# A change to a kernel

A Trainium2 kernel in raw Bass. Each change is traced through the code before it is run; then its result is given, and at the end why.

## The inputs

From the reference program:

~~~python
D_MODEL = 1024
BATCH = 1
SEQ = 512
DEPTH = 1
CHUNK = 64
N_META = 16
EPS = 1e-6
D_MIX = D_MODEL
M_HEADS = 4
M_HEAD_DIM = (D_MIX // 2) // M_HEADS
M_WIDTH = M_HEADS * M_HEAD_DIM
CONV_W = 4
F_HEADS = 8
F_HEAD_DIM = (D_MIX - M_WIDTH) // F_HEADS
F_WIDTH = F_HEADS * F_HEAD_DIM
Q_BLOCK = 128
PROJ_SIZES = (M_WIDTH, M_WIDTH, M_WIDTH, M_WIDTH, M_HEADS, M_HEADS, F_WIDTH, F_WIDTH, F_WIDTH, F_HEADS)
PROJ_DIM = 4 * M_WIDTH + 2 * M_HEADS + 3 * F_WIDTH + F_HEADS
PEER_HEADS = 8
N_KEYS = 128
N_EXPERTS = N_KEYS * N_KEYS
PEER_TOPK = 16
PEER_QDIM = 256
PEER_HALF = PEER_QDIM // 2
PEER_TOKEN_BLOCK = 128
D_FF = 2816
FOURIER_GROUPS = 8
FOURIER_GROUP_DIM = 64
D_FOURIER = FOURIER_GROUPS * FOURIER_GROUP_DIM
D_SCONV = 512
SCONV_WIDTH = 3
DN_HEADS = 4
DN_HEAD_DIM = 128
D_DN = DN_HEADS * DN_HEAD_DIM
DN_CONV_WIDTH = 3
N_BRANCH = 3
PROJ_SIZES_2 = (D_FOURIER, 3 * D_SCONV, 3 * D_DN, D_DN, 2 * DN_HEADS, 2 * DN_HEADS, N_BRANCH * D_MODEL)
def setup_inputs(seed=0):
    out = dict(first_inputs(seed))
    for name, value in second_inputs(seed + 1).items():
        if name != "x":
            out[name + "_2"] = value
    return out
def setup_inputs(seed=0):
    import zlib
    import numpy as np
    out = dict(_drawn_inputs(seed))
    spreads = {}
    factors = {'b_igate': 8.0,
     'm_out_norm': 4.64,
     'f_q_norm': 8.0,
     'f_k_norm': 8.0,
     'norm_ffn': 5.503,
     'dn_norm_2': 4.165}
    for name, (base, spread) in spreads.items():
        noise = np.random.default_rng([zlib.crc32(name.encode()), seed]).standard_normal(out[name].shape)
        drawn = base * np.exp(spread * noise) if base else spread * noise
        out[name] = __import__('jax').numpy.asarray(drawn.astype(out[name].dtype))
    for name, factor in factors.items():
        out[name] = (out[name] * factor).astype(out[name].dtype)
    return out
~~~

## The kernel

This version passes the check below. Parts that the changes do not touch are left out, as marked.

~~~python
from contextlib import ExitStack
import numpy as np
import concourse.bass as bass
from concourse import mybir
ALU = mybir.AluOpType
ACT = mybir.ActivationFunctionType
AX = mybir.AxisListType
F32 = mybir.dt.float32
F32R = mybir.dt.float32r
U32 = mybir.dt.uint32
P = 128
D = 1024
# ... lines 13 to 21 left out
PH, NK, TOPK = 8, 128, 16
# ... lines 23 to 27 left out
FLOWS = [(0, 0, 8), (0, 1, 3), (1, 0, 0), (1, 1, 6)]
SUB = 16
# ... lines 30 to 35 left out
def const_tables():
# ... lines 37 to 39 left out
    c["ident"] = np.eye(P)
# ... lines 41 to 49 left out
    c["sub"] = (i[:, None] // SUB == i[None, :] // SUB)
# ... lines 51 to 75 left out
for _k, _n in [("ident", P), ("ones", P), ("pick_pair", 32), ("pick_all", 32), ("pick_eight", 56), ("below", P), ("above", P), ("strict_f", P),
# ... lines 77 to 89 left out
class Steps:
    def __init__(self, sem, names, looped=False):
        self.sem, self.names, self.looped = sem, list(names), looped
        self.index = {n: i for i, n in enumerate(self.names)}
        assert len(self.index) == len(self.names)
    def at(self, eng, name, turn=0):
        v = turn * len(self.names) + (self.index[name] + (1 if self.looped else 0))
# ... lines 97 to 158 left out
class Tokens:
# ... lines 160 to 167 left out
    def banks(self, e, bank):
        return e.ps[:, bank, :] if self.kept else e.ps[:, bank:bank + 2, 0:HL]
# ... lines 170 to 174 left out
def tile_matmuls(nc, e, wt, k, blocks, rhs, bank, off=0, tokens=None, ready=None, own=False):
    tokens = tokens or EVERY
    for c in range(blocks):
# ... lines 178 to 180 left out
        for j, (part, lhsT) in enumerate(((0, wt.h), (1, wt.h), (0, wt.l))):
            for hf, cut in tokens.own_parts if own else tokens.parts:
                mm = nc.tensor.matmul(e.ps[:, bank + hf, 0:tokens.width], lhsT[:, wt.slot(k), col],
# ... lines 184 to 188 left out
class Queries:
# ... lines 190 to 208 left out
    def lo(self, dve, k):
        e, w = self.e, self.w
        high, low = self.weights(k)
        dve.wait_ge(e.hi_done, w.base + k + 1)
        self.nc.vector.tensor_tensor(low, e.ring[:, w.ring(k), 0:D], high.bitcast(F32),
# ... lines 214 to 224 left out
    def pe(self, pe):
        nc, e, n = self.nc, self.e, self.N
        def block(k, c):
            high, low = self.weights(k)
            hn = self.out.hn
            for j, (part, lhsT) in enumerate(((0, high), (1, high), (0, low))):
# ... lines 231 to 249 left out
        keep_warm(self.nc, e, 7, 8)
# ... lines 251 to 274 left out
        e, V, n, nb = self.e, self.nc.vector, self.N, T // P
# ... lines 276 to 283 left out
            for b in range(nb):
                mx = V.max(val[:, b, j, 0:8], s[:, b])
            mx.then_inc(ranked, 1)
            dve.wait_ge(ranked, 2 * j + 1)
            for b in range(nb):
                V.max_index(idx[:, b, j, 0:8], val[:, b, j, 0:8], s[:, b])
            for b in range(nb):
                drop = V.match_replace(left[:, b], val[:, b, j, 0:8], s[:, b], -3.0e38)
            drop.then_inc(dropped, 1)
            dve.wait_ge(dropped, j + 1)
            for b in range(nb):
                mx = V.max(val[:, b, j, 8:16], left[:, b])
            mx.then_inc(ranked, 1)
            dve.wait_ge(ranked, 2 * j + 2)
            for b in range(nb):
                mx = V.max_index(idx[:, b, j, 8:16], val[:, b, j, 8:16], left[:, b])
        mx.then_inc(ranked, 1)
        dve.wait_ge(ranked, 2 * n + 1)
    def pool(self, pool):
        pass
CA = 4
CB = TOPK // (CA + 1) + 1
NCAND = CA * TOPK + (TOPK - CA) * CB
LOG_TOPK, LOG_CB = TOPK.bit_length() - 1, CB.bit_length() - 1
DT = T - P
OWN = T // P - 1
RANKED = [OWN, *range(OWN)]
GT = 4
GB = 16
GR = 8
BK = GB // GT
NBLK = DT // GB
BATCHES = DT // GT
LOOP = 12
AHEAD, SPREAD, REST = 48, 72, 8
GQ, GP = 8, 4
NSLOT = PH * TOPK
BY_POOL, TURN = 40, 44
EXPS = (14, 23, 31, 39)
FIRST_FETCHES, TABLE_AT = (15, 19, 23, 27, 31, 35), NK - 7
def batches_of(n):
    j = n - AHEAD
    if not 0 <= j < SPREAD:
        return range(0)
    return range(j + (j + 2) // 3, j + 1 + (j + 3) // 3)
def dots_before(n):
# ... lines 330 to 337 stand in the diff
    return min(NSLOT, max(0, g - 2) + max(0, g // 16))
def mixes_of(g):
    return range(mixes_before(g), mixes_before(g + 1))
class Programs:
    def __init__(self, sp, pe, act, dve, pool):
        self.sp, self.pe, self.act, self.dve, self.pool = sp, pe, act, dve, pool
def phase_peer(nc, e, nxt, x, wt, spare, val, idx, idxf, k, tb, mb, own):
    V, A_, M = nc.vector, nc.scalar.activation, nc.tensor.matmul
    name = "w_uv"
    base, c = e.base[name], e.c
    nb = T // P
    gelu_done, spilled = e.sem("gelu_done"), [e.sem(f"spilled{s}") for s in range(SLOTS)]
    expd, turned = e.sem("gates_exp"), e.sem("gates_turned")
    hot, hot_act = e.sem("hot"), e.sem("hot_act")
    outer, stored, saved = e.sem("outer"), e.sem("stored"), [e.sem(f"saved{x}") for x in range(2)]
    g_in, gel_in = [e.sem(f"g_in{p}") for p in range(2)], [e.sem(f"gel_in{p}") for p in range(SLOTS)]
    weighed, rounded, ready, mixed = (e.sem(n) for n in ("weighed", "w_rounded", "w_ready", "mixed"))
    mine = Steps(e.sem("own"), ["turn", "left", "right", "row_id", "offset", "to_int", "gelu", "gate", "done"])
    rows_in, rows_used = [e.sem(f"rows_in{i}") for i in range(len(own.rows))], e.sem("rows_used")
    st = Steps(e.sem("topk"), ["cand", "max1", "idx1", "drop", "max2", "idx2", "split", "cvt", "change", "choose",
                               "ranks", "eq", "mul", "red"])
    soft = Steps(e.sem("gated"), ["sum", "recip", "scale"])
    order = list(range(2, DC)) + [0, 1]
    units, unit_in = e.sq, mb.gel
    uh, ul = ([w[:, 0], w[:, 1], third] for w, third in zip(wt, spare))
    def ring(n):
        return (base + n) % SLOTS
    def slot(n):
        return (2, (base + 1) % 2, base % 2)[n % 3]
    def hi(act, n):
        act.wait_ge(e.slot_full[ring(n)], 16 * ((base + n) // SLOTS + 1))
        act.wait_ge(e.tiles_used, base + n + 2)
        A_(uh[slot(n)], e.ring[:, ring(n), 0:D], ACT.Copy).then_inc(e.hi_done, 1)
    def lo(eng, ops, n):
        eng.wait_ge(e.hi_done, base + n + 1)
        ops.tensor_tensor(ul[slot(n)], e.ring[:, ring(n), 0:D], uh[slot(n)].bitcast(F32),
                          ALU.subtract).then_inc(e.lo_done, 1)
    def sp_program(sp):
        stream(e, sp, name, nxt)
    def pe_program(pe):
        pe.sem_inc(gelu_done, 2)
        pe.sem_inc(outer, GR)
        def own_columns():
            for ch in range(DC):
                for part in range(2):
                    mm = M(e.ps[:, 2 + ch // 4, ch % 4 * P:(ch % 4 + 1) * P], x[part][:, ch, DT:T].bitcast(F32), c["ident"],
# ... lines 384 to 391 left out
                           start=(ch == 0 and j == 0), stop=(ch == DC - 1 and j == 2))
            mm.then_inc(e.tiles_used, 1)
        def outers(it, m):
            per, r = LOOP * BATCHES // SPREAD, m % GR
            pe.wait_ge(hot, it * per + (m + 1))
            if r % 2:
                pe.wait_ge(hot_act, it * per + (m + 1))
            pe.wait_ge(stored, it * per + (m + 1))
            for t in range(GT):
                mm = M(e.ps[:, 4 + m % 4, t * P:(t + 1) * P], tb.cols[:, r, t], tb.rows[:, r, t])
            mm.then_inc(outer, 1)
        def mix(it, g, first=False, last=False):
            pe.wait_ge(e.lo_done, it * LOOP + (base + NK + g + 1))
            pe.wait_ge(ready, it * LOOP + (g + 1))
            for o in order:
                if first and o == 4:
                    pe.wait_ge(stored, BATCHES + 4)
                if first and o == 0:
                    pe.wait_ge(gelu_done, NK + 2)
                col = slice(o * P, (o + 1) * P)
                n = slot(NK + g)
                for j, (v, w) in enumerate(((uh, mb.wh), (uh, mb.wl), (ul, mb.wh))):
                    mm = M(e.ps[:, o, 0:DT], v[n][:, col], w[:, g % 2], start=(first and j == 0),
                           stop=(last and j == 2))
                if last:
                    pe.wait_ge(rows_used, 2 * NSLOT)
                    M(e.ps[:, o, DT:T], own.acc[:, o], c["ident"]).then_inc(mixed, 1)
            if not last:
                mm.then_inc(e.tiles_used, 1)
        own_columns()
        with pe.Fori(0, AHEAD // LOOP - 1) as it:
            for n in range(LOOP):
                hidden(it, n)
        for n in range(AHEAD - LOOP, TURN):
            hidden(0, n)
        soft.at(pe, "sum", nb)
        for b in range(OWN):
            for j, y in enumerate((k.row, k.col, k.gate)):
                mm = nc.tensor.transpose(e.ps[:, 4 + b, j * P:(j + 1) * P], y[:, b].rearrange("p h r -> p (h r)"),
                                         c["ident"])
            mm.then_inc(turned, 1)
        for n in range(TURN, AHEAD):
            hidden(0, n)
        with pe.Fori(0, SPREAD // LOOP) as it:
            for n in range(AHEAD, AHEAD + LOOP):
                hidden(it, n)
                for m in batches_of(n):
# ... lines 439 to 444 stand in the diff
            for g in range(4, 4 + LOOP):
                mix(it, g)
        for g in range(NK - 4, NK):
            mix(0, g, last=(g == NK - 1))
        pe.wait_ge(mixed, DC)
        pe.sem_inc(e.tiles_used, 1)
    def act_program(act):
        for s in range(SLOTS):
            act.sem_inc(spilled[s], 16)
        for s in range(2):
            act.sem_inc(saved[s], 16)
        act.sem_inc(stored, 4)
        def gelu(n):
            act.wait_ge(e.tiles_used, base + n + 5)
            act.wait_ge(spilled[n % SLOTS], 16 * (n // SLOTS + 1))
            A_(units[:, n % SLOTS, 0:DT], e.ps[:, n % 2, 0:DT], ACT.Gelu).then_inc(gelu_done, 1)
        def spill(n):
            act.wait_ge(gelu_done, n + 3)
            act.dma_start(e.htab[n], units[:, n % SLOTS, 0:DT]).then_inc(spilled[n % SLOTS], 16)
        def columns(m):
            act.wait_ge(outer, m + 1)
            for t in range(GT):
                off = A_(tb.cols[:, m % GR, t], c["iota"], ACT.Abs, bias=e.colT[:, m * GT + t:m * GT + t + 1], scale=-1.0)
            off.then_inc(hot_act, 1)
            act.wait_ge(hot_act, m)
            A_(tb.cols[:, m % GR], tb.cols[:, m % GR], ACT.Relu, bias=e.one, scale=-1.0).then_inc(hot_act, 1)
        def evac(m):
            blk = m // BK
            if m % BK == 0:
                act.wait_ge(saved[blk % 2], 16 * (blk // 2 + 1))
            act.wait_ge(outer, m + GR + 1)
            t0 = (m % BK) * GT
            A_(tb.table[:, blk % 2].rearrange("p i t -> p t i")[:, t0:t0 + GT, :],
               e.ps[:, 4 + m % 4, :].rearrange("p (t i) -> p t i", t=GT), ACT.Copy).then_inc(stored, 1)
            if m % BK == BK - 1:
                act.wait_ge(stored, m + 5)
                act.dma_start(e.gtab[blk], tb.table[:, blk % 2].rearrange("p i t -> p (i t)")).then_inc(saved[blk % 2], 16)
        def round_w(g):
            act.wait_ge(weighed, g + 1)
            act.wait_ge(e.tiles_used, base + NK + g + 3)
            A_(mb.wh[:, g % 2], unit_in[:, g % SLOTS], ACT.Copy).then_inc(rounded, 1)
        def load_units(g):
            act.wait_ge(spilled[g % SLOTS], 16 * (g // SLOTS + 2))
            act.dma_start(unit_in[:, g % SLOTS], e.htab[g]).then_inc(gel_in[g % SLOTS], 16)
        hi(act, 1)
        mine.at(act, "left")
        for i in range(2):
            A_(own.x[:, 4 * i:4 * i + 4], e.ps[:, 2 + i, :].rearrange("p (c t) -> p c t", c=4), ACT.Copy).then_inc(mine.sem, 1)
        for n in range(NK):
# ... lines 494 to 497 left out
            if n in EXPS:
                turn = EXPS.index(n)
# ... lines 500 to 511 left out
            for m in batches_of(n):
                evac(m)
                if m % 2 and m + GR < BATCHES:
                    columns(m + GR)
            if n == TABLE_AT + 1:
                act.wait_ge(outer, BATCHES + GR)
# ... lines 518 to 523 left out
        act.wait_ge(rows_used, NSLOT)
# ... lines 525 to 533 left out
    def pool_program(pool):
        pool.wait_ge(e.lo_done, base)
        u_rows, v_rows = e.w["u_rows"], e.w[name].rearrange("k p d -> (k p) d")
        def fetch(s):
            part, i = divmod(s, NSLOT)
# ... lines 539 to 549 left out
        for n in range(BY_POOL):
# ... lines 551 to 553 left out
            if n in FIRST_FETCHES:
                fetch(FIRST_FETCHES.index(n))
        for n in range(BY_POOL - 1, NK):
            for s in dots_of(n - 1):
                fetch(s + len(own.rows))
            if n == TABLE_AT:
                pool.wait_ge(outer, BATCHES + GR)
# ... lines 561 to 568 left out
        for g in range(NK):
            for s in mixes_of(g - 1):
                if s + len(own.rows) < NSLOT:
                    fetch(NSLOT + s + len(own.rows))
# ... lines 573 to 576 left out
    def dve_program(dve):
# ... lines 578 to 686 left out
        def add(s):
            y, w = block(NSLOT + s), own.dots[:, s:s + 1]
# ... lines 689 to 691 left out
            else:
                dve.wait_ge(rows_used, NSLOT + s)
# ... lines 694 to 708 left out
        for n in range(BY_POOL - 2, NK):
# ... lines 710 to 712 left out
            if n == AHEAD - 1:
                dve.wait_ge(turned, 2 * OWN)
            for m in batches_of(n + 1):
# ... lines 716 to 735 left out
class Front:
    def __init__(self, nc, e, tag, gain, hn, tokens):
        self.nc, self.e, self.gain, self.hn, self.tk, self.cut = nc, e, gain, hn, tokens, tokens.cols
        self.own = tokens.own
        self.by_act, self.by_dve, self.total = e.sem(f"{tag}_by_act"), e.sem(f"{tag}_by_dve"), e.sem(f"{tag}_total")
        self.squares, self.rooted = DC, 2 * DC + 1
        self.sums, self.scaled = DC, 2 * DC
    def act_split(self, first=0, last=DC):
        for c in range(first, last):
            self.nc.scalar.activation(self.hn[0][:, c, self.own], self.e.h[:, c, self.cut], ACT.Copy,
                                      scale=self.gain[:, c:c + 1]).then_inc(self.by_act, 1)
    def act_squares(self, act):
        e = self.e
        for c in range(DC):
            if c >= 4:
                act.wait_ge(self.by_dve, self.sums + max(1, c - 4))
            self.nc.scalar.activation(e.sq[:, c % 4, self.cut], e.h[:, c, self.cut],
                                      ACT.Square).then_inc(self.by_act, 1)
    def act_root(self, act):
        act.wait_ge(self.total, 1)
        self.nc.scalar.activation(self.tk.view(self.e.r0), self.tk.banks(self.e, 6), ACT.Sqrt, bias=self.e.eps,
                                  scale=1.0 / D).then_inc(self.by_act, 1)
    def dve_split(self, dve):
        for c in range(DC):
            dve.wait_ge(self.by_act, c + 1)
            self.nc.vector.scalar_tensor_tensor(
                out=self.hn[1][:, c, self.own], in0=self.e.h[:, c, self.cut], scalar=self.gain[:, c:c + 1],
                in1=self.hn[0][:, c, self.own].bitcast(F32), op0=ALU.mult, op1=ALU.subtract).then_inc(self.by_dve, 1)
    def dve_sums(self, dve):
        e, cut = self.e, self.cut
        for c in range(1, DC):
            dve.wait_ge(self.by_act, self.squares + c + 1)
            if c > 1:
                dve.wait_ge(self.by_dve, self.sums + c - 1)
            self.nc.vector.tensor_tensor(e.r1[:, cut], e.sq[:, 0, cut] if c == 1 else e.r1[:, cut], e.sq[:, c % 4, cut],
                                         ALU.add).then_inc(self.by_dve, 1)
    def dve_scale(self, dve):
        e, cut = self.e, self.cut
        dve.wait_ge(self.by_act, self.rooted)
        self.nc.vector.reciprocal(e.r1[:, cut], e.r0[:, cut]).then_inc(self.by_dve, 1)
        dve.wait_ge(self.by_dve, self.scaled)
    def pe_ready(self, pe):
        def ready(c):
            pe.wait_ge(self.by_dve, c + 1)
        return ready
    def pe_rooted(self, pe):
        pe.wait_ge(self.by_act, self.rooted)
# ... lines 783 to 791 stand in the diff
    return mm
class Close:
    def __init__(self, nc, e, tag, gain, y, tail, tokens, bank=0, split=True):
        self.nc, self.e, self.gain, self.y, self.tk, self.cut = nc, e, gain, y, tokens, tokens.cols
        self.bank, (self.bias, self.by) = bank, (e.eps4, 4.0 / D) if tail == 0.5 else (e.eps, 1.0 / D)
        self.by_act, self.summed, self.total = e.sem(f"{tag}_by_act"), e.sem(f"{tag}_summed"), e.sem(f"{tag}_total")
        self.by_dve, self.unfolded = e.sem(f"{tag}_by_dve"), e.sem(f"{tag}_unfolded")
        self.added = e.sem(f"{tag}_added") if split else None
        self.moved = e.sem(f"{tag}_moved") if split and not tokens.kept else None
        self.odd_done = None
        self.fold = len(tokens.parts) * tokens.width // 4
        self.root, self.inverse = e.r1[:, 0:self.fold], e.r1[:, self.fold:2 * self.fold]
    def act_table(self, act):
        self.nc.scalar.activation(self.e.spare, self.e.one, ACT.Sqrt)
    def act_square(self, act, c):
        if c >= 2:
            act.wait_ge(self.summed, max(1, c - 2))
        self.nc.scalar.activation(self.e.sq[:, c % 2, self.cut], self.y[:, c, self.cut],
                                  ACT.Square).then_inc(self.by_act, 1)
    def act_root(self, act):
        act.wait_ge(self.total, 1)
        self.nc.scalar.activation(self.root, self.e.ps[:, self.bank, 0:self.fold], ACT.Sqrt, bias=self.bias,
                                  scale=self.by).then_inc(self.by_act, 1)
    def pool_sums(self, pool):
        e, cut = self.e, self.cut
        for c in range(1, DC - 1):
            pool.wait_ge(self.by_act, c + 1)
            if c > 1:
                pool.wait_ge(self.summed, c - 1)
            self.nc.gpsimd.tensor_tensor(e.r0[:, cut], e.sq[:, 0, cut] if c == 1 else e.r0[:, cut],
                                         e.sq[:, c % 2, cut], ALU.add).then_inc(self.summed, 1)
    def pe_total(self, pe):
        e, M, w = self.e, self.nc.tensor.matmul, self.fold
        def folded_sum(src, first):
            for q in range(4):
                at = self.cut.start + q * w
                mm = M(e.ps[32 * q:32 * q + 32, self.bank, 0:w], e.c["ones"][:, 0:32], src[:, at:at + w], start=first,
                       stop=not first)
            return mm
        pe.wait_ge(self.summed, DC - 2)
        folded_sum(e.r0, True)
        keep_warm(self.nc, e, self.bank + 1, 3)
        pe.wait_ge(self.by_act, DC)
        folded_sum(e.sq[:, (DC - 1) % 2], False).then_inc(self.total, 1)
        keep_warm(self.nc, e, self.bank + 1, 5)
        pe.wait_ge(self.by_dve, 1)
        for q in range(4):
            row, at = e.c["ident"][:, 32 * q:32 * q + 1].broadcast_to([P, P]), q * w % self.tk.width
            mm = M(e.ps[:, self.bank + 1 + q * w // self.tk.width, at:at + w], row, self.inverse)
# ... lines 841 to 844 left out
    def dve_scale(self, dve):
        dve.wait_ge(self.unfolded, 1)
        return self.tk.banks(self.e, self.bank + 1)
    def places(self):
        step, free = len(self.tk.parts), 4 // len(self.tk.parts)
        return [(c, 4 + i % free * step, i + 1 - free) for i, c in enumerate(range(0, DC, 2))]
    def pe_add(self, pe):
        M, e = self.nc.tensor.matmul, self.e
        for c, bank, left in self.places():
            if left > 0:
                pe.wait_ge(self.moved, left)
            for hf, part in self.tk.parts:
                M(e.ps[:, bank + hf, 0:self.tk.width], e.c["ident"], e.h[:, c, part], start=True, stop=False)
            pe.wait_ge(self.by_dve, c + 2)
            for hf, part in self.tk.parts:
                mm = M(e.ps[:, bank + hf, 0:self.tk.width], e.c["ident"], self.y[:, c, part], start=False, stop=True)
            mm.then_inc(self.added, 1)
    def act_move(self, act):
        for i, (c, bank, _) in enumerate(self.places()):
            act.wait_ge(self.added, i + 1)
            ins = self.nc.scalar.activation(self.tk.view(self.e.h[:, c]), self.tk.banks(self.e, bank), ACT.Copy)
# ... lines 866 to 868 left out
        e, cut, V, view = self.e, self.cut, self.nc.vector, self.tk.view
# ... lines 870 to 896 left out
class Ffn:
# ... lines 898 to 936 left out
    def pe(self, pe):
        nc, e, tk = self.nc, self.e, self.tk
        pe.sem_inc(self.taken, SLOTS)
        keep_warm(nc, e, 0, 12)
# ... lines 941 to 993 left out
        e, tk, V = self.e, self.tk, self.nc.vector
# ... lines 995 to 1025 left out
    def pool(self, pool):
        pool.sem_inc(self.g_lo, 2)
        def low(it, j, p):
            pool.wait_ge(self.g_hi, it * 2 + (p + 1))
            self.nc.gpsimd.tensor_tensor(
                self.g[1][:, it * 2 + j, self.own], self.prod[:, j % 2, self.cut],
                self.g[0][:, it * 2 + j, self.own].bitcast(F32), ALU.subtract).then_inc(self.g_lo, 1)
        for s in (0, 2):
            with pool.Fori(0, self.n[s] // 4) as it:
                for j in range(2):
                    low(it, j, self.pairs[s] + j)
# ... lines 1037 to 1069 left out
class Mixer:
# ... lines 1071 to 1097 left out
    def bank(self, n):
# ... lines 1099 to 1107 left out
    def pe(self, pe):
        nc, e, b = self.nc, self.e, self.b
        M = nc.tensor.matmul
        at = slice(SPREAD_AT, SPREAD_AT + 16)
# ... lines 1112 to 1161 left out
        keep_warm(nc, e, 0, 12)
        for n, (w, k) in enumerate(self.tiles):
            p, before = self.bank(n)
# ... lines 1165 to 1191 left out
        p, before = self.bank(len(self.tiles))
        pe.wait_ge(self.taken, before + 1)
        keep_warm(nc, e, 2 * p, 6)
# ... lines 1195 to 1197 left out
        at = slice(SPREAD_AT, SPREAD_AT + 16)
# ... lines 1199 to 1282 left out
    def dve(self, dve):
        nc, e, b = self.nc, self.e, self.b
        V = nc.vector
        at = slice(SPREAD_AT, SPREAD_AT + 16)
        r, cut = e.r1, KEPT.cols
        step, tap = Tally(dve, self.sconv_step), Tally(dve, self.tap)
# ... lines 1289 to 1359 left out
        def evac(n):
            w, k = self.tiles[n]
            w.computed(dve, 0, k)
            z = 2 * self.bank(n)[0]
# ... lines 1364 to 1432 left out
class Inner:
    CONV, FQ, V, MO, N = 1, 9, 17, 25, 29
# ... lines 1435 to 1446 left out
    def bank(self, n):
# ... lines 1448 to 1464 left out
    def pe(self, pe):
        nc, e, g, st = self.nc, self.e, self.g, self.st
        M = nc.tensor.matmul
        at = slice(SPREAD_AT, SPREAD_AT + 16)
# ... lines 1469 to 1499 left out
        def turn(j):
# ... lines 1501 to 1503 left out
            for b, (t0, rows) in enumerate(TB):
                o = e.ps[0:rows, 4 + b // 4, b % 4 * P:b % 4 * P + P]
                mm = nc.tensor.transpose(o, e.sq[:, j % 2, t0:t0 + rows], e.c["ident"])
            mm.then_inc(self.turned, 1)
        for n in range(self.N):
            p, before = self.bank(n)
# ... lines 1510 to 1533 left out
        at, cut = slice(SPREAD_AT, SPREAD_AT + 16), KEPT.cols
# ... lines 1535 to 1582 left out
    def dve(self, dve):
        nc, e, g, st = self.nc, self.e, self.g, self.st
        V = nc.vector
        at, cut, r = slice(SPREAD_AT, SPREAD_AT + 16), KEPT.cols, e.r1
# ... lines 1587 to 1593 left out
        def evac(n):
            self.w.computed(dve, 0, n)
            z = 2 * self.bank(n)[0]
# ... lines 1597 to 1690 left out
class Heads:
# ... lines 1692 to 1695 left out
    def __init__(self, nc, e, g, z, qz, vm, vf, a, masks, inner):
# ... lines 1697 to 1701 left out
        self.guard, self.den, self.ss, self.t, self.rec = (a.take(4, MH) for _ in range(5))
# ... lines 1703 to 1708 left out
    def orders(self):
        pe, act, dve = [("guard",)], [], []
        for h in range(MH):
# ... lines 1712 to 1714 left out
            act += [("nm", h)] + [("guard",)] * (h == 0) + [("exp", h, 4), ("exp", h, 0)]
# ... lines 1716 to 1745 left out
    def after_act(self, eng, *step):
        eng.wait_ge(self.by_act, self.act_at[step])
    def after_dve(self, eng, *step):
        eng.wait_ge(self.by_dve, self.dve_at[step])
    def weights(self, h, b):
        return self.pt[0:TB[b][1], h % 2, self.AT[b]:self.AT[b] + self.WIDTH[b]]
    def sums(self, h):
        return self.e.ps[:, 4 + 2 * (h % 2):6 + 2 * (h % 2), 0:2 * (P + 1)].rearrange("p x (b c) -> p x b c", b=2)
    def pair(self, n):
        return n if n < 12 else 12 + (n - 12) // 2
    def place(self, n):
        hs, b = self.items[n]
        t0 = TB[b][0]
        return hs, b, t0, [(n % 2) * 1024 + i * WIDE + (WIDE - t0 if t0 + P > WIDE else 0) for i in range(len(hs))]
    def row(self, n, i):
        return self.fp[:, n % 2, i * self.ROW:i * self.ROW + self.place(n)[2] + P]
    def turned(self, n):
        hs, b = self.items[n]
        step, heads = (T if b else T // 2) if len(hs) == 2 else 2 * T, len(hs)
        x = self.e.psf[:, 2048:2048 + heads * step].rearrange("p (i c) -> p i c", i=heads)
        y = self.fpT[:, n % 2].rearrange("p (i c) -> p i c", i=heads)
        return x, y
    def sp(self, sp):
        pass
    def pe(self, pe):
        nc, e, g, z = self.nc, self.e, self.g, self.z
        M, TR, ps, psf, ident = nc.tensor.matmul, nc.tensor.transpose, e.ps, e.psf, e.c["ident"]
        q, k = z[:, 0:4], z[:, 4:8]
        for step in self.pe_order:
            what = step[0]
            if what == "guard":
                pe.wait_ge(self.inner.silu, 8)
                pe.wait_ge(self.inner.vt_out, 8)
                pe.wait_ge(self.inner.taken, self.inner.N)
                for b in range(4):
                    t = slice(TB[b][0], TB[b][0] + P)
                    M(ps[:, 3, 4 * b:4 * b + 4], g.rmax[:, t], e.c["bc_nm"][0:4, 0:4 * P:P], start=True, stop=False)
                    mm = M(ps[:, 3, 4 * b:4 * b + 4], g.cum[:, t], e.c["sel_nf"][0:16], start=False, stop=True)
            elif what == "nm":
                h = step[1]
                if h:
                    self.after_act(pe, "nm", h - 1)
                mm = M(ps[:, 2, :], e.c["bc_nm"][0:4, h * P:(h + 1) * P], g.rmax[:, META:L])
            elif what == "fill":
                h, b = step[1:]
                u = self.fills.index((h, b))
                if u >= 2:
                    self.after_dve(pe, "weigh", *self.fills[u - 2])
                t0, rows = TB[b]
# ... lines 1795 to 1800 stand in the diff
                for j in [4] + list(range(b + 1)):
                    rows, at = TB[j][1], (b - j if j < 4 else b) * P
                    mm = M(self.sums(h)[:, b // 2, b % 2], self.weights(h, j)[:, at:at + P], self.vm[0:rows, j, h],
                           start=(j == 4), stop=(j == b))
            elif what == "scores":
                hs, b, t0, bases = self.place(step[1])
                if step[1] >= 2:
                    self.after_act(pe, "soft", step[1] - 2)
                elif step[1] == 0:
                    pe.wait_ge(self.inner.picked, FH)
                    self.after_dve(pe, "weigh", MH - 1, 3)
                else:
                    self.after_act(pe, "nm", MH - 1)
                end = t0 + P
                for h, base in zip(hs, bases):
                    for a, o in ((0, t0), (t0, end)) if end > WIDE else ((0, end),):
                        M(psf[:, base + a:base + o], self.qz[:, h, t0:end], z[:, (8 if h % 2 else 12) + h // 2, a:o],
                          start=True, stop=(o == t0))
                    if step[1] == 0:
                        pe.wait_ge(self.masked, 2)
                    mm = M(psf[:, base + t0:base + end], self.one_of, self.mask, start=False, stop=True)
            elif what == "turn":
                n = step[1]
                hs, b, t0, _ = self.place(n)
                if n == 0:
                    self.after_act(pe, "rows", 2)
                    keep_warm(nc, e, 4, 4)
                self.after_dve(pe, "scale", n)
                if n:
                    self.after_act(pe, "evac", n - 1)
                if n == 4:
                    self.after_dve(pe, "gate", MH - 1)
                x, _ = self.turned(n)
                for i in range(len(hs)):
                    row = self.row(n, i)
                    for j in range(b + 1):
                        at = TB[j][0]
                        TR(x[:, i, j * P:(j + 1) * P], row[:, at:at + P], ident)
                    mm = TR(x[0:META, i, (b + 1) * P:(b + 2) * P], row[:, 0:META], ident)
            elif what == "mix":
                n = step[1]
                hs, b, _, _ = self.place(n)
                pair = self.pair(n)
                if pair >= 2:
                    self.after_dve(pe, "out", pair - 2)
                else:
                    self.after_act(pe, "rows", MH - 1)
                if n == 0:
                    keep_warm(nc, e, 6, 5)
                self.after_act(pe, "evac", n)
# ... lines 1851 to 1857 left out
            else:
# ... lines 1859 to 1862 left out
                for b in range(4):
                    mm = TR(ps[:, 5, b * P:(b + 1) * P], self.y[:, h, b], ident)
            mm.then_inc(self.by_pe, 1)
    def act(self, act):
        nc, e, g = self.nc, self.e, self.g
        A_, ps, psf = nc.scalar.activation, e.ps, e.psf
        for step in self.act_order:
# ... lines 1870 to 1876 left out
            elif what == "guard":
                self.after_pe(act, "guard")
                ins = A_(self.guard.rearrange("p b h -> p (b h)"), ps[:, 3, 0:4 * MH], ACT.Exp)
            elif what == "exp":
                h, b = step[1:]
                u, rows, at = self.fills.index((h, b)), TB[b][1], T - self.WIDTH[b]
# ... lines 1883 to 1889 left out
                else:
                    self.after_act(act, "nm", h)
# ... lines 1892 to 1898 left out
            elif what == "square":
                h = step[1]
                self.after_act(act, "rows", h)
# ... lines 1902 to 1925 left out
    def dve(self, dve):
        nc, e, g, z = self.nc, self.e, self.g, self.z
        V, ps, psf = nc.vector, e.ps, e.psf
        for step in self.dve_order:
            what = step[0]
            if what == "diag":
                h = step[1]
                self.after_act(dve, "nm", h)
                if h:
                    self.after_act(dve, "exp", h - 1, 3)
# ... lines 1936 to 1938 left out
            elif what == "weigh":
                h, b = step[1:]
                u, rows, at = self.fills.index((h, b)), TB[b][1], T - self.WIDTH[b]
                self.after_act(dve, "exp", h, b)
# ... lines 1943 to 1947 left out
            elif what == "den":
                h = step[1]
                self.after_act(dve, "rows", h)
                ins = V.tensor_tensor(self.den[:, :, h], self.den[:, :, h], self.guard[:, :, h], ALU.max)
# ... lines 1952 to 1954 left out
            elif what == "mean1":
                self.after_dve(dve, "inverse")
                self.after_act(dve, "square", MH - 1)
# ... lines 1958 to 1961 left out
            elif what == "unroot":
                self.after_act(dve, "root")
# ... lines 1964 to 1983 left out
            elif what == "recip":
                n = step[1]
                k = len(self.items[n][0])
                self.after_act(dve, "soft", n)
# ... lines 1988 to 2000 left out
    def pool(self, pool):
        pool.wait_ge(self.inner.picked, FH)
        pool.wait_ge(self.by_pe, 1)
        for x, name in ((self.one_of, "ident"), (self.mask, "above")):
            self.nc.gpsimd.tensor_copy(x, self.e.c[name]).then_inc(self.masked, 1)
class Out:
# ... lines 2007 to 2014 left out
    def pe(self, pe):
# ... lines 2016 to 2018 left out
        keep_warm(nc, e, 0, 7)
# ... lines 2020 to 2050 left out
    def low(self, eng, ops, c):
        eng.wait_ge(self.y_hi, c + 1)
        if c:
            eng.wait_ge(self.y_lo, c)
        cut = KEPT.cols
        ops.tensor_tensor(self.y[1][:, c], self.z[:, c, cut], self.y[0][:, c].bitcast(F32),
                          ALU.subtract).then_inc(self.y_lo, 1)
# ... lines 2058 to 2064 left out
    def dve(self, dve):
        e, cut, V = self.e, KEPT.cols, self.nc.vector
        self.w.lo(dve, 0, 0)
        for c in range(0, DC, 2):
            self.low(dve, V, c)
# ... lines 2070 to 2088 left out
    def pool(self, pool):
        for c in range(1, DC, 2):
            self.low(pool, self.nc.gpsimd, c)
# ... lines 2092 to 2094 left out
class Rest:
# ... lines 2096 to 2109 left out
    def pe(self, pe):
        nc, e, b = self.nc, self.e, self.b
        keep_warm(nc, e, 4, 3)
# ... lines 2113 to 2118 left out
        keep_warm(nc, e, 4, 7)
        pe.wait_ge(self.normed, 1)
        for i in range(4):
            for q in range(4):
                row = e.c["ident"][:, 32 * q + 8 * i:32 * q + 8 * i + 1].broadcast_to([P, P])
# ... lines 2124 to 2129 left out
        for n, (w, k) in enumerate(self.tiles):
            w.wait(pe, 0, k)
            if n >= SLOTS:
                pe.wait_ge(self.taken, n - SLOTS + 1)
            src, blocks = (b.br2, 4) if n < DC else (b.m, DC)
            tile_matmuls(nc, e, w, k, blocks, lambda part, c: src[part][:, c], n % SLOTS, tokens=KEPT, own=True,
                         ready=operand if n == 0 else column if n == DC else None).then_inc(e.tiles_used, 1)
        pe.wait_ge(self.taken, 2 * DC - 3)
        self.close.pe_total(pe)
        self.close.pe_add(pe)
    def act(self, act):
        e, b, A_ = self.e, self.b, self.nc.scalar.activation
        cut = KEPT.cols
        for i in range(4):
            A_(b.squares[:, i, cut], e.sq[:, i, cut], ACT.Square).then_inc(self.squared, 1)
        for n in range(2):
            w, k = self.tiles[n]
            w.hi(act, 0, k)
        act.wait_ge(self.hsum, 4)
        A_(self.root, e.ps[:, 0, 0:P], ACT.Sqrt, bias=e.eps, scale=1.0 / P).then_inc(self.squared, 1)
        for i in range(4):
            act.wait_ge(self.gated, i + 1)
            A_(b.br2[0][:, i], e.sq[:, i, cut], ACT.Copy).then_inc(self.b_hi, 1)
        for n in range(2 * DC):
            if n + 2 < 2 * DC:
                w, k = self.tiles[n + 2]
                w.hi(act, 0, k)
            if n < DC:
                act.wait_ge(self.merged, n + 1)
                A_(b.m[0][:, n], b.merged[:, n, cut], ACT.Copy).then_inc(self.m_hi, 1)
            else:
                act.wait_ge(self.taken, n + 1)
                self.close.act_square(act, n - DC)
        self.close.act_root(act)
        self.close.act_move(act)
    def dve(self, dve):
        e, b, V = self.e, self.b, self.nc.vector
        cut = KEPT.cols
        for n in range(2):
            w, k = self.tiles[n]
            w.lo(dve, 0, k)
        dve.wait_ge(self.squared, 5)
        V.reciprocal(self.inverse, self.root).then_inc(self.normed, 1)
        for i in range(4):
            x = e.sq[:, i, cut]
            dve.wait_ge(self.hsum, i + 5)
            V.scalar_tensor_tensor(out=x, in0=x, scalar=e.p["dn"], in1=e.ps[:, 4 + i, :], op0=ALU.mult,
# ... lines 2177 to 2184 stand in the diff
                w.lo(dve, 0, k)
        for n in range(2 * DC):
            w, k = self.tiles[n]
            w.computed(dve, 0, k)
            z = e.ps[:, n % SLOTS, :]
            if n < DC:
                x = e.sq[:, n % 2, cut]
                if n < 2:
                    dve.wait_ge(self.b_lo, 4 + 4)
                V.tensor_tensor(x, z, b.g2[:, n, cut], ALU.mult).then_inc(self.taken, 1)
                low(n)
                dve.wait_ge(self.taken, n + 1)
                V.tensor_tensor(b.merged[:, n, cut], b.merged[:, n, cut], x, ALU.add).then_inc(self.merged, 1)
            else:
                V.tensor_copy(b.y[:, n - DC, cut], z).then_inc(self.taken, 1)
                low(n)
        self.close.dve_finish(dve)
    def low(self, eng, ops, i):
        b, cut = self.b, KEPT.cols
        eng.wait_ge(self.b_hi, 4 + i + 1)
        if i:
            eng.wait_ge(self.b_lo, 4 + i)
        ops.tensor_tensor(b.br2[1][:, i], self.e.sq[:, i, cut], b.br2[0][:, i].bitcast(F32),
                          ALU.subtract).then_inc(self.b_lo, 1)
    def pool(self, pool):
        b, cut = self.b, KEPT.cols
        for i in (0, 2):
            self.low(pool, self.nc.gpsimd, i)
        for n in range(DC):
            pool.wait_ge(self.m_hi, n + 1)
            self.nc.gpsimd.tensor_tensor(b.m[1][:, n], b.merged[:, n, cut], b.m[0][:, n].bitcast(F32),
                                         ALU.subtract).then_inc(self.m_lo, 1)
        self.close.pool_sums(pool)
class Chain:
    GROUPS = [("in",), ("args",), ("exps",), ("x1", "eb"), ("d",), ("fz",), ("tr1", "hold"), ("tre",), ("p2",),
              ("p2e", "kd"), ("p4",), ("p4e", "z2"), ("p8",), ("p8e", "z3"), ("z4p",), ("z4",), ("fw",),
              ("fwe", "zte"), ("f2",), ("f2e", "v1e"), ("f4",), ("f4e", "v2e"), ("v4",), ("v4e",), ("vn",), ("vne",),
              ("o",), ("oe",)]
    HEAD = [("in",), ("args",), ("exps",), ("x1",), ("fz",), ("tr1",), ("tre",), ("p2",), ("p2e", "kd"), ("p4",),
            ("p4e", "z2"), ("p8",), ("p8e", "z3"), ("z4p",), ("z4",), ("fw",), ("zte",), ("vn",), ("vne",), ("o",),
            ("oe",)]
    ON = {"PE": ("in", "tr1", "p2", "p4", "p8", "z4p", "fw", "f2", "f4", "v4", "vn", "o"),
          "ACT": ("exps", "eb", "tre", "p2e", "p4e", "p8e", "fwe", "f2e", "f4e", "vne")}
    def __init__(self, sem, d, p, start):
        self.sem, self.d, self.p = sem, d, p
        self.before, self.turn = {}, {}
        n = 0
        if d:
            self.before["zero", None], self.turn["zero", None], n = 0, start - 1, 1
        at = start
        for c in (range(len(CHUNKS)) if d == 0 else range(len(CHUNKS) - 1, 0, -1)):
            for group in (self.GROUPS if c else self.HEAD):
                for name in group:
                    self.before[name, c], self.turn[name, c] = n, at
                n += len(group)
                at += 1 if c else 0.5
    def wait(self, eng, name, c):
        if self.before[name, c]:
            eng.wait_ge(self.sem, self.before[name, c])
def turns(flows, engine):
    rest = Chain.ON["PE"] + Chain.ON["ACT"]
    steps = [(f.turn[step], i, f, *step) for i, f in enumerate(flows) for step in f.before]
    steps = [s for s in steps if (s[3] in Chain.ON[engine] if engine in Chain.ON else s[3] not in rest)]
    return [s[2:] for s in sorted(steps, key=lambda s: s[:2])]
def phase_delta(nc, e, g, z, w, out):
    flows = [Chain(e.sem(f"dl{d}{p}"), d, p, start) for d, p, start in FLOWS]
    c = e.c
    q, kk, v = z[:, 0:4], z[:, 4:8], z[:, 8:12]
    after, strict = [c["below"], c["above"]], [c["strict_f"], c["strict_b"]]
    pieces = e.ps.rearrange("p b (x h c) -> p b x h c", x=2, h=2)
    def place(f, j, rows, n):
        return pieces[0:rows, 2 * flows.index(f) + j // 2, j % 2, :, 0:n]
    def both(f, m):
        return pieces[0:m, 2 * flows.index(f), :, :, 0:m]
    def chunk(n):
        t0, m = CHUNKS[n]
        return slice(t0, t0 + m), m
    def cut(x, m):
        return x[0:m, :, 0:m]
    with nc.Block() as block:
        @block.tensor
        def _(pe):
            M, TR = nc.tensor.matmul, nc.tensor.transpose
# ... lines 2268 to 2273 stand in the diff
                k = kk[:, pair, t]
                A, B, C, E = (place(f, j, m, m) for j in range(4))
                wide = place(f, 3, m, P)
                ident = c["ident"][0:m, 0:m]
                U, V = ([cut(x[:, i], m) for i in range(2)] for x in (b.u, b.v))
                zz, zt, D = cut(b.z, m), cut(b.et, m), cut(b.w, m) if n else V[1]
                def prod(dst, lhsT, rhs):
                    for h in range(2):
                        mm = M(dst[:, h], lhsT[:, h], rhs[:, h])
                    return mm
                f.wait(pe, name, n)
                if name == "in":
                    row = (g.cum, g.back)[f.d][:, t]
                    for h in range(2):
                        i = 4 * f.d + 2 * f.p + h
                        M(place(f, 0, P, m)[:, h], c["bc_g"][0:16, i * P:(i + 1) * P], row)
                    mm = prod(C, k, k)
                    if n:
                        mm = prod(E, k, q[:, pair, t])
                elif name == "tr1":
                    for h in range(2):
                        mm = TR(A[:, h], D[:, h], ident)
                        if n:
                            mm = TR(B[:, h], V[0][:, h], ident)
                elif name == "p2":
                    prod(A, U[0], D)
                    prod(B, D, U[0])
                    for h in range(2):
                        mm = TR(wide[:, h], k[:, h], c["ident"])
                elif name == "p4":
                    prod(A, V[1], V[0])
                    prod(B, V[0], V[1])
                    mm = prod(C, V[1], zz)
                elif name == "p8":
                    prod(A, V[0], V[1])
                    prod(C, V[1], zz)
                    for h in range(2):
                        mm = TR(wide[:, h], v[:, 2 * f.p + h, t], c["ident"])
                elif name == "z4p":
                    mm = prod(C, V[0], zz)
                elif name == "fw":
                    if n:
                        prod(A, U[1], zz)
                        prod(B, zz, U[1])
                    for h in range(2):
                        mm = TR(C[:, h], zz[:, h], ident)
# ... lines 2320 to 2340 left out
        def _(act):
            A_ = nc.scalar.activation
            for f, name, n in turns(flows, "ACT"):
# ... lines 2344 to 2364 left out
        def _(dve):
            V_ = nc.vector
            TT, STT = V_.tensor_tensor, V_.scalar_tensor_tensor
            order = turns(flows, "DVE")
            written = {}
            for f, name, n in order:
# ... lines 2371 to 2397 left out
                elif name == "fz":
                    if n:
                        TT(V[:, 0], V[:, 1], b.w[0:m], ALU.subtract)
                    ins = TT(zz, b.w[0:m] if n else V[:, 1], mask(c["ident"]), ALU.add)
# ... lines 2402 to 2439 left out
    def __init__(self, region, at=0):
# ... lines 2441 to 2457 left out
def hybrid_kernel(nc, w, out, stop=None):
    with ExitStack() as ctx:
# ... lines 2460 to 2479 left out
        ps = ctx.enter_context(nc.psum_tensor("ps", [P, 8, WIDE], F32))
        e.ps = ps[:]
# ... lines 2482 to 2488 left out
        at = 0
# ... lines 2490 to 2508 left out
        with ExitStack() as outer:
# ... lines 2510 to 2546 left out
            own.u_ids, own.v_ids, own.gate, own.dots = (work.at(f"own_{x}", at + 4 * i * NSLOT, NSLOT)
# ... lines 2548 to 2642 left out
        for at, p in parts:
# ... lines 2644 to 2708 left out
~~~

## The check

Each version is built for the chip and then run in the instruction-level simulator with its race detector on. The run must end, and the outputs must be finite and agree with the reference within bounds. A version can fail by a data race, a semaphore race, a deadlock, NaN or inf, wrong values, a read of memory that it has not written, or a refusal by the build. The simulator fills memory that was never written with NaN and refuses most reads of bytes that still belong to an earlier tile.

## Change 1, to the kernel above

~~~diff
--- before.py
+++ after.py
@@ -330,8 +330,8 @@
     if n <= AHEAD:
         return 2 * max(0, n - BY_POOL + 2)
     if n <= AHEAD + SPREAD:
-        return 20 + batches_of(n - 1).stop
-    return min(NSLOT, 20 + BATCHES + 2 * (n - AHEAD - SPREAD))
+        return 20 + (NSLOT - REST - 18) * (n - AHEAD) // SPREAD
+    return min(NSLOT, NSLOT - REST + 2 + n - AHEAD - SPREAD)
 def dots_of(n):
     return range(dots_before(n), dots_before(n + 1))
 def mixes_before(g):
@@ -439,6 +439,7 @@
                     outers(it, m)
         for n in range(NK - REST, NK):
             hidden(0, n)
+        keep_warm(nc, e, 2, 10)
         for g in range(4):
             mix(0, g, first=(g == 0))
         with pe.Fori(0, (NK - 8) // LOOP) as it:
@@ -783,9 +784,9 @@
     def pe_total(self, pe):
         pe.wait_ge(self.by_dve, self.sums + DC - 1)
         column_sums(self.nc, self.e, self.tk, 6, self.e.r1, True, True).then_inc(self.total, 1)
-def keep_warm(nc, e, bank, n):
+def keep_warm(nc, e, bank, n, at=0):
     for _ in range(n):
-        nc.tensor.matmul(e.ps[:, bank, 0:P], e.c["ident"], e.c["ident"])
+        nc.tensor.matmul(e.ps[:, bank, at:P], e.c["ident"], e.c["ident"][:, at:P])
 def column_sums(nc, e, tk, bank, src, start, stop):
     for hf, part in tk.parts:
         mm = nc.tensor.matmul(e.ps[:, bank + hf, 0:tk.width], e.c["ones"], src[:, part], start=start, stop=stop)
@@ -1795,6 +1796,9 @@
                 mm = M(ps[0:rows, u % 2, T - self.WIDTH[b]:T], k[:, h, t0:t0 + rows], q[:, h, L - self.WIDTH[b]:L])
             elif what == "sum":
                 h, b = step[1:]
+                if b == 0:
+                    self.after_act(pe, "guard")
+                    keep_warm(nc, e, 3, 2)
                 self.after_dve(pe, "weigh", h, b)
                 if h >= 2 and b % 2 == 0:
                     self.after_act(pe, "rows", h - 2)
@@ -2177,8 +2181,8 @@
                                    op1=ALU.mult).then_inc(self.normed, 1)
             dve.wait_ge(self.normed, i + 2)
             V.tensor_tensor(x, x, b.zz[:, i, cut], ALU.mult).then_inc(self.gated, 1)
-            if i % 2:
-                self.low(dve, V, i)
+            if i >= 2:
+                self.low(dve, V, 2 * i - 3)
         def low(n):
             if n + 2 < 2 * DC:
                 w, k = self.tiles[n + 2]
@@ -2268,6 +2272,8 @@
             for step, (f, name, n) in enumerate(turns(flows, "PE")):
                 if step == 2:
                     keep_warm(nc, e, 0, 10)
+                elif 2 < step < 18:
+                    keep_warm(nc, e, 2 * flows.index(flows[1]), 2, SUB)
                 b = w[f.d, f.p]
                 t, m = chunk(n)
                 pair = slice(2 * f.p, 2 * f.p + 2)
~~~

### Trace

1. Hunks in order.
 - `dots_before` gets a new spread for 48 < n <= 120 and a new tail. This moves the Pool `fetch` steps (`rows_in`, `rows_used`).
 - `keep_warm(nc, e, 2, 10)` stands before the first `mix`: PSUM bank 2, columns 0:128.
 - `keep_warm` gains `at`: output `ps[:, bank, at:P]`, moving `ident[:, at:P]`.
 - Heads "sum" with b == 0: a wait on ACT "guard", then two warm matmuls into bank 3.
 - Rest DVE: `low` for odd i moves from trips 1, 3 to trips 2, 3 (`b_hi`, `b_lo`).
 - `phase_delta`, PE steps 3 to 17: two warm matmuls each, bank `2 * flows.index(flows[1])` = 2, columns 16:128.

2. `dots_before`. DT = BATCHES·GT. The old function at n = 120 gives 20 + 96 = 116, with `batches_of(119).stop` = 72 + 74 // 3 = 96. New: n = 48 gives 20; n = 49 gives 20 + 102 // 72 = 21; n = 84 gives 20 + 51 = 71; n = 120 gives 122. The tail is 122 + (n − 120), so 123 at 121 and 128 at 126, held by `min`. Is any slot dropped or doubled? The branches meet at 48 (20) and 120 (122), the function never falls, and `dots_of` takes differences, so the Pool loop from `dots_of(38)` to `dots_of(126)` covers 0..127 once, one or two per turn as before.

3. Can the new spread deadlock Pool and DVE? The `fetch` order over s is unchanged; only its place among turns moves by a few slots. `pool.wait_ge(outer, BATCHES + GR)` stands at n = 121, where `dots_of(120)` has been fetched. The last outer batch is issued for n = 119. The outers' own waits are on `hot`, `hot_act` and `stored`. DVE's consuming lines are left out; the printed lines show no cycle.

4. Warm matmuls in bank 2 before `mix`. Who used bank 2 last? `own_columns` wrote banks 2 and 3, and ACT copied them to `own.x` before its loop of `gelu`. `hidden` uses banks n % 2 (from `gelu`'s operand), outers banks 4 to 7, `turned` banks 4 to 6. The body of `hidden` is left out, but `gelu_done` is seeded with 2 for it and comes from ACT instructions that follow those copies in ACT's FIFO. Then `mix(0, 0, first=True)` begins at o = 2 with `start=(first and j == 0)`, which clears the bits of the bank and overwrites 0:DT. The warm data cannot survive. No semaphore count changes. This place holds.

5. `keep_warm` with `at`. For at = 0, `ident[:, 0:P]` is the same operand as before. For at = 16 the output is [128, 112] and the moving operand [128, 112]: shapes agree and fit one bank.

6. Heads. `after_act(pe, "guard")` looks up `act_at[("guard",)]`, and ACT's list has `("guard",)` at h == 0 before `("exp", 0, 4)`. PE's guard is the first element of `pe`, and `sum` needs a `weigh`, which needs an `exp` behind guard, so the added wait closes no cycle.

7. Is bank 3 free at every `sum` with b == 0? Fills use banks 0 and 1, `nm` bank 2, sums banks 4 to 7. Odd `scores` items use base 1024, thus banks 2 and 3. `scores` 0 waits for `weigh(MH-1, 3)`, the last weigh, while `sum(3, 0)` needs only `weigh(3, 0)`. Whether `sum(3, 0)` stands ahead of `scores` 1 lies in `orders`, whose lines are left out. This stays open but looks likely to be fine.

8. Rest. Trip 2 runs `low(1)`: `b_hi` >= 6 (ACT after `gated` >= 2, met on trip 1) and `b_lo` >= 5 (Pool's `low(0)`). Trip 3 runs `low(3)`: `b_hi` >= 8, `b_lo` >= 7. Pool's `low(2)` waits for `b_lo` >= 6, given on DVE's trip 2, and `b_hi` >= 7, given after `gated` 3, which DVE increments before `low(1)`. No cycle. `e.sq[:, 1]` is overwritten only after `dve.wait_ge(self.b_lo, 4 + 4)`. Closed.

9. `phase_delta`: the order of PE steps. Flow 1 starts at turn 3 and runs chunk 0 at half turns: in 3, tr1 5.5, p2 6.5, p4 7.5, p8 8.5, z4p 9.5, fw 10.5, vn 11.5, o 12.5. Flow 2 has in 0, tr1 6, p2 8, p4 10, p8 12; flow 3 in 6, tr1 12; flow 0 in 8, tr1 10.5, p2 11.5. Sorted: step 0 is f2 in, 1 f1 in, 2 f1 tr1, 3 f2 tr1, 4 f3 in, 5 f1 p2, 6 f1 p4, 9 f1 p8, 13 f1 fw, 15 f1 vn, 17 f3 tr1. So the window lies inside flow 1's chunk 0, apparently the 16-wide meta chunk (`CHUNKS` is not printed).

10. Does the warm write touch flow 1's bytes? `place(f, 0, m, m)` is bank 2, x = 0, columns 0:16 for h = 0 and 128:144 for h = 1; B starts at 256. Columns 16:128 are free of these. The target of "vn", which could be 128 wide, is left out.

11. Does it touch flow 1's bank while another engine reads it? Step 2 is f1 tr1: `TR(A[:, h], D[:, h], ident)` into bank 2. ACT's "tre" is the next step of flow 1's chain and evacuates that transpose, the only thing tr1 writes at n = 0. Step 3 issues `keep_warm(nc, e, 2, 2, 16)` ahead of `f.wait`, and that wait is on flow 2's semaphore. Thus PE writes bank 2, all 128 partitions, right behind tr1, and nothing orders it with ACT's read of partitions 0:16 of the same bank. The same recurs at step 6 after p2 (unless its own chain wait came first, which it does not: the warm precedes it) and at step 7 after p4.

12. Disjoint columns do not help by the Trainium skill's page on PSUM: TensorE writing and ScalarE reading one bank and quadrant together raise a collision, whatever the bytes. The printed chain keeps engines apart by bank: the products that feed "p4e" and "z2" lie in A, B (bank 2i) and C (bank 2i + 1). The earlier `keep_warm(nc, e, 0, 10)` at step 2 used bank 0, untouched before step 7.

13. Weighing. Hunks 1, 2, 3 and 5 close; Heads depends on an unprinted order. The unordered warm writes into bank 2 against ACT's reads of flow 1 are the fault met first, from PE step 3 on. The doubt is whether the detector judges by bank or by byte, since the printed columns were kept disjoint. The forecast is a PSUM bank conflict.

Verdict before the run: it fails with a data race (chance of passing: 45 in 100).

### Result

The version failed with a data race.

~~~text
PsumBankConflict: PSUM bank conflict (core 0): Activation READ(ps) and the earlier PE WRITE(ps) both use PSUM bank 2, partitions 0-31, and nothing orders them: the earlier instruction is PE instruction #14660 and engine Activation is only synchronized with PE instructions through #14658.
Prior Instruction I-20475 :  PE Matmult out=[dt.float32@ps_set+1040:[[4096, 128], [1, 112]]] in=[dt.float32@const_tab_set+16:[[4000, 128], [1, 112]], dt.float32@const_tab_set:[[4000, 128], [1, 128]]] start_tensor_calc=True stop_tensor_calc=True tile_size=(128, 128) tile_position=(0, 0) 
Current Instruction I-21701 : ACT Activation wait:S[dl01]>=6 out=[dt.float32@delta_20446_set+3072:[[12288, 16], [128, 2], [1, 16]]] in=[dt.float32@ps_set+1024:[[4096, 16], [128, 2], [1, 16]], 0, 1, 0] func=ActivationFunctionType.Copy  update:S[dl01]++1
~~~

## Trying a fix

Step 11 of the trace found this fault. The prior instruction is the warm write from `ps_set+1040`, bank 2 at column 16; the current one is flow 1's "tre", waiting `S[dl01]>=6`. A repair needs a bank without readers: bank 0 before flow 0's "in" at step 7, then bank 2 only behind flow 1's own wait.

~~~diff
--- before.py
+++ after.py
@@ -2273,6 +2273,6 @@
                 if step == 2:
                     keep_warm(nc, e, 0, 10)
-                elif 2 < step < 18:
-                    keep_warm(nc, e, 2 * flows.index(flows[1]), 2, SUB)
+                elif 2 < step < 7:
+                    keep_warm(nc, e, 0, 2)
                 b = w[f.d, f.p]
                 t, m = chunk(n)
@@ -2289,4 +2289,6 @@
                     return mm
                 f.wait(pe, name, n)
+                if 6 < step < 18 and f is flows[1]:
+                    keep_warm(nc, e, 2 * flows.index(f), 4, SUB)
                 if name == "in":
                     row = (g.cum, g.back)[f.d][:, t]
~~~

Bank 0 has no user in this phase before step 7, and the step 2 warm already writes it. Behind flow 1's wait every earlier step of its chain is complete, and its next readers wait for the PE step behind the warm. Columns 16:128 miss the 16-wide A blocks. The added risk is a left-out "vn" that relies on earlier bank state. The Heads warm in bank 3 depends on the unprinted `orders` and could show next. A pass is likelier than not. Chance of passing: 77 in 100.

The patched version passed the check.

The pass confirms that the `PsumBankConflict` is gone; the patched version was not run on a chip. The patch cures the fault: bank 0 has no reader in this phase before step 7, and the later warm matmuls follow flow 1's wait. It gives up part of the change: 24 warm matmuls instead of 30, and from step 7 on none that fills a wait. The "vn" lines stay unread, and no run tested the Heads warm alone.

## Why change 1 failed

The deciding rule, given by the PSUM page of the Trainium skill and applied by the checker, goes by bank and quadrant, so the disjoint columns chosen with `SUB` are no protection. Before the change each flow's banks were written only behind that flow's own `f.wait`, apart from the warm matmuls at step 2 in the still unused bank 0.

A chip would be harmed when the accesses overlap: that page reports `PSUM_COLLISION`, status 1004 and mostly wrong read data.

The trace in hindsight. Step 11 decided it, with step 12's rule. Step 9's order of PE steps and step 10's columns recount correctly, as do the values of `dots_before` in step 2. Step 2's "one or two per turn as before" misses the last turn: `dots_of(126)` is empty before and after the change, which does no harm.

The result settles the doubt of step 13: between two engines in PSUM the detector judges by bank and quadrant, not by byte. Steps 3, 4 and 7 rested on left-out lines (DVE's consuming lines, the body of `hidden`, and `orders`). The patched version keeps all three of those places, so the check accepts them; step 7's open order is closed for the simulator only.

The recurrences in step 11, after p2 and after p4, were not reached by the failing run. The patched version has neither: the warm at step 6 goes to bank 0, and step 7 has none.

To carry over. When a filler matmul is added between chain steps on PE, check which other engine may still be reading or writing its target PSUM bank and quadrant, and which wait stands before the filler; unused columns of a busy bank do not make it safe.
